# A change to a kernel

A Trainium2 kernel in Tile. Each change is traced through the code before it is run; then its result is given, and at the end why.

## The inputs

From the reference program:

~~~python
D_MODEL = 2048
BATCH = 1
SEQ = 256
DEPTH = 2
N_A_LAYERS = DEPTH // 2
N_B_LAYERS = DEPTH - N_A_LAYERS
NSA_HEADS = 16
NSA_KV_HEADS = 4
NSA_GROUP = NSA_HEADS // NSA_KV_HEADS
NSA_HEAD_DIM = D_MODEL // NSA_HEADS
CMP_BLOCK = 32
CMP_STRIDE = 16
CMP_HIDDEN = 4 * NSA_HEAD_DIM
SEL_BLOCK = 64
SEL_TOPK = 16
WINDOW = 512
FORCE_SCORE = 1.0e4
NSA_IN_COLS = NSA_HEADS * NSA_HEAD_DIM + 6 * NSA_KV_HEADS * NSA_HEAD_DIM + 3 * NSA_HEADS
DIFF_HEADS = 16
DIFF_KV_HEADS = 4
DIFF_GROUP = DIFF_HEADS // DIFF_KV_HEADS
DIFF_HEAD_DIM = D_MODEL // (2 * DIFF_HEADS)
DIFF_KV_COLS = DIFF_KV_HEADS * 2 * DIFF_HEAD_DIM * 2
D_FF = 4 * D_MODEL
ROPE_THETA = 500000.0
ROPE_FRACTION = 4
Q_BLOCK = 128
NORM_EPS = 1e-6
kernel_name = "yoco_nsa_diffattn_hybrid"
_drawn_inputs = setup_inputs
def setup_inputs(seed: int = 0) -> dict:
    key = jax.random.key(seed)
    ks = jax.random.split(key, 20)
    f32 = jnp.float32
    nrm = lambda k, shape, s: jax.random.normal(k, shape, f32) * s
    dk, d = NSA_HEAD_DIM, DIFF_HEAD_DIM
    return {
        "x": nrm(ks[0], (BATCH, SEQ, D_MODEL), 1.0),
        "attn_norm_g": 1.0 + nrm(ks[1], (DEPTH, D_MODEL), 0.02),
        "mlp_norm_g": 1.0 + nrm(ks[2], (DEPTH, D_MODEL), 0.02),
        "final_norm_g": 1.0 + nrm(ks[3], (D_MODEL,), 0.02),
        "nsa_w_in": nrm(ks[4], (N_A_LAYERS, D_MODEL, NSA_IN_COLS), D_MODEL ** -0.5),
        "nsa_cmp_pos": nrm(ks[5], (N_A_LAYERS, 2, CMP_BLOCK, dk), 0.1),
        "nsa_cmp_w1": nrm(ks[6], (N_A_LAYERS, 2, CMP_BLOCK * dk, CMP_HIDDEN), (CMP_BLOCK * dk) ** -0.5),
        "nsa_cmp_w2": nrm(ks[7], (N_A_LAYERS, 2, CMP_HIDDEN, dk), CMP_HIDDEN ** -0.5),
        "nsa_w_out": nrm(ks[8], (N_A_LAYERS, D_MODEL, D_MODEL), D_MODEL ** -0.5),
        "kv_norm_g": 1.0 + nrm(ks[9], (D_MODEL,), 0.02),
        "kv_w_shared": nrm(ks[10], (D_MODEL, DIFF_KV_COLS), D_MODEL ** -0.5),
        "diff_w_q": nrm(ks[11], (N_B_LAYERS, D_MODEL, 2 * DIFF_HEADS * d), D_MODEL ** -0.5),
        "diff_lambda": nrm(ks[12], (N_B_LAYERS, 4, d), 0.1),
        "diff_subln_g": 1.0 + nrm(ks[13], (N_B_LAYERS, 2 * d), 0.02),
        "diff_w_out": nrm(ks[14], (N_B_LAYERS, DIFF_HEADS * 2 * d, D_MODEL), D_MODEL ** -0.5),
        "mlp_w_up": nrm(ks[15], (DEPTH, D_MODEL, D_FF), D_MODEL ** -0.5),
        "mlp_w_down": nrm(ks[16], (DEPTH, D_FF, D_MODEL), D_FF ** -0.5),
    }
def setup_inputs(seed=0):
    import zlib
    import numpy as np
    out = dict(_drawn_inputs(seed))
    spreads = {}
    factors = {'attn_norm_g': 6.256, 'final_norm_g': 2.935, 'kv_norm_g': 6.159, 'diff_subln_g': 7.152}
    for name, (base, spread) in spreads.items():
        noise = np.random.default_rng([zlib.crc32(name.encode()), seed]).standard_normal(out[name].shape)
        drawn = base * np.exp(spread * noise) if base else spread * noise
        out[name] = __import__('jax').numpy.asarray(drawn.astype(out[name].dtype))
    for name, factor in factors.items():
        out[name] = (out[name] * factor).astype(out[name].dtype)
    return out
~~~

## The kernel

This version passes the check below.

~~~python
import heapq
import math
from contextlib import ExitStack
import concourse.bass as bass
import concourse.tile as tile
from concourse import mybir
from concourse._compat import with_exitstack
F32 = mybir.dt.float32
F32R = mybir.dt.float32r
AF = mybir.ActivationFunctionType
ALU = mybir.AluOpType
AX = mybir.AxisListType
P = 128
S = 256
D = 2048
NH = 16
DFF = 8192
EPS = 1e-6
NEG = -3.0e38
FLOOR = -1.0e38
WAIT_Q, WAIT_S, WAIT_P, WAIT_D, WAIT_O = 2.5, 9.0, 5.0, 7.5, 4.0
LAMBDA_INIT = 0.8 - 0.6 * math.exp(-0.3 * 1)
@with_exitstack
def kernel_body(
    ctx: ExitStack,
    tc: tile.TileContext,
    x_in: bass.AP,
    attn_norm_g: bass.AP,
    mlp_norm_g: bass.AP,
    final_norm_g: bass.AP,
    nsa_w_in: bass.AP,
    nsa_cmp_pos: bass.AP,
    nsa_cmp_w1: bass.AP,
    nsa_cmp_w2: bass.AP,
    nsa_w_out: bass.AP,
    kv_norm_g: bass.AP,
    kv_w_shared: bass.AP,
    diff_w_q: bass.AP,
    diff_lambda: bass.AP,
    diff_subln_g: bass.AP,
    diff_w_out: bass.AP,
    mlp_w_up: bass.AP,
    mlp_w_down: bass.AP,
    consts: bass.AP,
    out: bass.AP,
):
    nc = tc.nc
    cp = ctx.enter_context(tc.tile_pool(name="cp", bufs=1))
    sb = ctx.enter_context(tc.tile_pool(name="sb", bufs=2))
    pp = ctx.enter_context(tc.tile_pool(name="pp", bufs=2, space=bass.MemoryType.PSUM))
    uid = [0]
    def name(s):
        uid[0] += 1
        return f"{s}_{uid[0]}"
    BUFS = dict(raw=4, wh=4, wl=4, big=4, kv=4, q=3, qth=2, qtl=2, sa=2, sbt=2,
                psh=1, psl=1, pwh=1, pwl=1,
                ss=2, rs=2, rb=1, nrs=1, mx=3, den=3, sq=2)
    def T(shape, tag, dt=F32):
        return sb.tile(shape, dt, tag=tag, name=name(tag), bufs=BUFS[tag])
    PB = dict(acc=4, tp=4)
    def PT(tag):
        return pp.tile([P, 512], F32, tag=tag, name=name(tag), bufs=PB[tag])
    clock = [0.0]
    tasks = []
    seq = [0]
    class Task:
        def __init__(self, gen):
            self.gen = gen
            self.done = False
    def put(task, delay):
        seq[0] += 1
        heapq.heappush(tasks, (clock[0] + delay, seq[0], task))
    def spawn(gen, delay=0.0):
        task = Task(gen)
        put(task, delay)
        return task
    def step():
        _, _, task = heapq.heappop(tasks)
        try:
            put(task, next(task.gen))
        except StopIteration:
            task.done = True
    def tick():
        while tasks and tasks[0][0] <= clock[0]:
            step()
    def drain(*todo):
        for task in todo:
            while not task.done:
                clock[0] = max(clock[0], tasks[0][0])
                step()
    class Slots:
        def __init__(self, n):
            self.n = n
        def take(self):
            while self.n == 0:
                yield 0.3
            self.n -= 1
        def give(self):
            self.n += 1
    s_q, s_s, s_p, s_o = Slots(2), Slots(2), Slots(1), Slots(1)
    def mm(o, l, r, start, stop, shared=False):
        nc.tensor.matmul(o, lhsT=l, rhs=r, start=start, stop=stop, skip_group_check=shared)
        clock[0] += max(o.shape[-1], 256) / 2400.0
    def transpose(o, i, idn):
        nc.tensor.transpose(o, i, idn)
        clock[0] += 0.11
    def mm3(o, lh, ll, rh, rl, start, stop):
        mm(o, lh, rh, start, False)
        mm(o, lh, rl, False, False)
        mm(o, ll, rh, False, stop)
    def split(h, l, src, scale=None):
        if scale is None:
            nc.scalar.activation(h, src, AF.Copy)
            nc.vector.tensor_tensor(l, src, h.bitcast(F32), ALU.subtract)
        else:
            nc.scalar.activation(h, src, AF.Copy, scale=scale)
            nc.vector.scalar_tensor_tensor(l, src, scale, h.bitcast(F32), ALU.mult, ALU.subtract)
    cst = cp.tile([P, 640], F32, name="cst")
    ident = cst[:, 0:128]
    cmask = cst[:, 128:384]
    vmask = cst[:, 384:448]
    cosA = cst[:, 448:512].rearrange("p (t r) -> p t r", t=2)
    sinA = cst[:, 512:576].rearrange("p (t r) -> p t r", t=2)
    cosB = cst[:, 576:608].rearrange("p (t r) -> p t r", t=2)
    sinB = cst[:, 608:640].rearrange("p (t r) -> p t r", t=2)
    nc.scalar.dma_start(ident, consts[:, 0:128])
    x = [cp.tile([P, 2, 512], F32, name=f"x{c}") for c in range(4)]
    xv = x_in[0].rearrange("(t p) c -> p t c", p=P)
    grow_a = T([32, P], "psh")
    nc.scalar.dma_start(grow_a, attn_norm_g.rearrange("l (k p) -> (l k) p", p=P))
    nc.scalar.dma_start(cst[:, 128:640], consts[:, 128:640])
    grow = T([P, P], "psl")
    nc.vector.memset(grow, 0.0)
    nc.gpsimd.dma_start(grow[0:32, :], mlp_norm_g.rearrange("l (k p) -> (l k) p", p=P))
    nc.gpsimd.dma_start(grow[32:48, :], kv_norm_g.rearrange("(k p) -> k p", p=P))
    nc.gpsimd.dma_start(grow[48:49, :], diff_subln_g)
    nc.gpsimd.dma_start(grow[64:128, :], nsa_cmp_pos[0].rearrange("j l d -> (j l) d"))
    gates = cp.tile([P, 2, 48], F32, name="gates")
    gcol = cp.tile([P, 32], F32, name="gcol")
    gcol2 = cp.tile([P, P], F32, name="gcol2")
    pcol = gcol2[:, 64:128]
    lnh = cp.tile([P, 2], F32, name="lnh")
    nc.gpsimd.memset(lnh, -0.5)
    def g_attn(layer, k):
        return gcol[:, layer * 16 + k:layer * 16 + k + 1]
    def g_mlp(layer, k):
        return gcol2[:, layer * 16 + k:layer * 16 + k + 1]
    def g_kv(k):
        return gcol2[:, 32 + k:33 + k]
    plan = []
    def add_units(w, rows, c0):
        for r in rows:
            plan.append(w[r * 512:(r + 1) * 512, c0:c0 + 512])
    win = nsa_w_in[0]
    for c in (4, 5):
        add_units(win, range(4), c * 512)
    order_c = [(6, 0, 0), (7, 0, 4), (8, 1, 0), (9, 1, 4)]
    for c, j, u0 in order_c:
        for u in range(4):
            add_units(win, [u], c * 512)
            add_units(nsa_cmp_w1[0, j], [u0 + u], 0)
    for c in range(4):
        add_units(win, range(4), c * 512)
    def out_order():
        return ([(c, g) for c in (0, 1) for g in range(3)] + [(0, 3), (1, 3)]
                + [(c, g) for c in (2, 3) for g in range(4)])
    for c, g in out_order():
        add_units(nsa_w_out[0], [g], c * 512)
    def mlp_plan(layer):
        for G in range(4):
            for c in range(4):
                add_units(mlp_w_up[layer], range(4), G * 2048 + c * 512)
            for c in range(4):
                add_units(mlp_w_down[layer], range(4 * G, 4 * G + 4), c * 512)
    mlp_plan(0)
    for c in range(2):
        add_units(kv_w_shared, range(4), c * 512)
    for c in range(4):
        add_units(diff_w_q[0], range(4), c * 512)
    for c, g in out_order():
        add_units(diff_w_out[0], [g], c * 512)
    mlp_plan(1)
    raws = {}
    units = {}
    pos = dict(raw=0, split=0, use=0)
    def issue_raw():
        i = pos["raw"]
        if i >= len(plan):
            return
        pos["raw"] += 1
        hv = []
        for hf in range(2):
            r = T([P, 2, 512], "raw")
            nc.sync.dma_start(r, plan[i][hf * 256:(hf + 1) * 256].rearrange("(k p) c -> p k c", p=P))
            hv.append(r)
        raws[i] = hv
    def issue_split():
        i = pos["split"]
        if i >= len(plan):
            return
        pos["split"] += 1
        us = []
        for r in raws.pop(i):
            h = T([P, 2, 512], "wh", F32R)
            l = T([P, 2, 512], "wl", F32R)
            split(h, l, r)
            us.append((h, l))
        units[i] = us
    def advance():
        with tc.high_priority():
            while pos["raw"] < min(len(plan), pos["use"] + 4):
                issue_raw()
            while pos["split"] < min(len(plan), pos["use"] + 2):
                issue_split()
    def next_unit():
        advance()
        i = pos["use"]
        pos["use"] += 1
        return units.pop(i)
    def unit_mm(us, ps, lhs, start, stop):
        for kk in range(4):
            wh, wl = us[kk // 2]
            h, l = lhs(kk)
            for t in range(2):
                ts = slice(t * P, (t + 1) * P)
                mm3(ps[t], h[:, ts], l[:, ts], wh[:, kk % 2, :], wl[:, kk % 2, :],
                    start and kk == 0, stop and kk == 3)
            tick()
    def new_stats():
        return T([P, 2, 4], "ss"), T([P, 2], "rs")
    def stat_chunk(ss, c):
        for t in range(2):
            junk = T([P, 512], "sa")
            nc.scalar.activation(junk, x[c][:, t, :], AF.Square, accum_out=ss[:, t, c:c + 1])
    def finish_stats(ss, rs):
        nc.vector.tensor_reduce(rs, ss, AX.X, ALU.add)
        nc.vector.tensor_scalar(rs, rs, 1.0 / D, EPS, ALU.mult, ALU.add)
        nc.gpsimd.tensor_tensor(rs, rs, lnh, ALU.pow)
    def xt_chunk(c, sets):
        for pr in range(2):
            if pr:
                yield 0.8
            tp = PT("tp")
            for kk in range(2):
                k = pr * 2 + kk
                for t in range(2):
                    transpose(tp[:, kk * 256 + t * P:kk * 256 + (t + 1) * P],
                                        x[c][:, t, k * P:(k + 1) * P], ident)
            for gf, th, tl in sets:
                for kk in range(2):
                    k = c * 4 + pr * 2 + kk
                    split(th[:, k, :], tl[:, k, :], tp[:, kk * 256:(kk + 1) * 256], gf(k))
    def new_xt():
        return T([P, 16, 256], "big", F32R), T([P, 16, 256], "big", F32R)
    def rope(dst, src, n, rot, ct, stb):
        h = rot // 2
        sv = src.rearrange("p t (n d) -> p t n d", n=n)
        dv = dst.rearrange("p t (n d) -> p t n d", n=n)
        b = T([P, 2, n, rot], "rb")
        for t in range(2):
            nc.gpsimd.tensor_tensor(b[:, t, :, 0:h], sv[:, t, :, h:rot],
                                    stb[:, t, None, 0:h].to_broadcast([P, n, h]), ALU.mult)
            nc.gpsimd.tensor_tensor(b[:, t, :, h:rot], sv[:, t, :, 0:h],
                                    stb[:, t, None, h:rot].to_broadcast([P, n, h]), ALU.mult)
        rv = dv[:, :, :, 0:rot]
        nc.gpsimd.tensor_tensor(rv, sv[:, :, :, 0:rot], ct[:, :, None, :].to_broadcast([P, 2, n, rot]), ALU.mult)
        nc.gpsimd.tensor_tensor(rv, rv, b, ALU.add)
    def evac_tok(ps, rs):
        o = T([P, 2, 512], "q")
        for t in range(2):
            nc.scalar.activation(o[:, t, :], ps[t], AF.Copy, scale=rs[:, t:t + 1])
        return o
    def transpose_k(src, th, tl):
        for pr in range(2):
            if pr:
                yield 0.8
            tp = PT("tp")
            for hh in range(2):
                for t in range(2):
                    h = pr * 2 + hh
                    transpose(tp[:, hh * 256 + t * P:hh * 256 + (t + 1) * P],
                              src[:, t, h * P:(h + 1) * P], ident)
            hs = slice(2 * pr, 2 * pr + 2)
            split(th[:, hs], tl[:, hs], tp.rearrange("p (h t q) -> p h t q", h=2, t=2))
    def split_v(ps, rs, vh, vl):
        for t in range(2):
            split(vh[:, t, :], vl[:, t, :], ps[t], rs[:, t:t + 1])
    def new_kv(*shape):
        return T([P, *shape], "kv", F32R)
    ctx.enter_context(tc.manual_schedule(engines={mybir.EngineType.PE}))
    for c in range(4):
        with tc.high_priority():
            nc.sync.dma_start(x[c], xv[:, :, c * 512:(c + 1) * 512])
        if c < 2:
            with tc.high_priority():
                issue_raw()
    tp = PT("tp")
    transpose(tp[:, 0:32], grow_a, ident[0:32, 0:32])
    nc.vector.tensor_copy(gcol, tp[:, 0:32])
    gsub = cp.tile([P, 1], F32, name="gsub")
    def late_columns():
        tp = PT("tp")
        transpose(tp[:, 0:128], grow, ident)
        nc.vector.tensor_copy(gcol2, tp[:, 0:128])
        nc.vector.tensor_scalar(gsub, gcol2[:, 48:49], 1.0 - LAMBDA_INIT, None, ALU.mult)
        yield 0.0
    ss, rs = new_stats()
    xh, xl = new_xt()
    xts = [spawn(xt_chunk(c, [(lambda k: g_attn(0, k), xh, xl)]), 0.001 * c) for c in range(4)]
    drain(xts[0])
    nrs = T([P, 2], "nrs")
    spawn(late_columns(), 10.0)
    gw = T([P, 16, 48], "q")
    def xlhs(xh, xl, base):
        return lambda kk: (xh[:, base + kk, :], xl[:, base + kk, :])
    def proj(xh, xl, between=None, before=None):
        ps = [PT("acc"), PT("acc")]
        for u in range(4):
            if before is not None:
                drain(before[u])
                tick()
            unit_mm(next_unit(), ps, xlhs(xh, xl, 4 * u), u == 0, u == 3)
            if between is not None:
                between(u)
        return ps
    def make_X(tok, X, j):
        yield 2.0
        ya = [T([P, 16, 4, 15], "q") for _ in range(2)]
        for pr in range(2):
            if pr:
                yield 1.5
            tp = PT("tp")
            for hh in range(2):
                for t in range(2):
                    h = pr * 2 + hh
                    transpose(tp[:, hh * 256 + t * P:hh * 256 + (t + 1) * P],
                                        tok[:, t, h * P:(h + 1) * P], ident)
            tv = tp.rearrange("p (h q) -> p h q", h=2)
            for a in range(2):
                src = tv[:, :, 16 * a:16 * a + 240].rearrange("p h (n b) -> p b h n", b=16)
                pb = pcol[:, j * 32 + 16 * a:j * 32 + 16 * a + 16]
                nc.vector.tensor_tensor(ya[a][:, :, 2 * pr:2 * pr + 2, :], src,
                                        pb[:, :, None, None].to_broadcast([P, 16, 2, 15]), ALU.add)
        for a in range(2):
            split(X[:, 16 * a:16 * a + 16, 0:60], X[:, 16 * a:16 * a + 16, 60:120],
                  ya[a].rearrange("p b h n -> p b (h n)"))
    def load_gw():
        nc.gpsimd.dma_start(gw, win[:, 5120:5168].rearrange("(k p) c -> p k c", p=P))
        yield 0.0
    spawn(load_gw(), 8.0)
    X, tX = [], []
    for j in range(2):
        ps = proj(xh, xl, before=None if j else xts)
        if j == 0:
            for c in range(4):
                stat_chunk(ss, c)
            finish_stats(ss, rs)
            nc.vector.tensor_scalar(nrs, rs, -1.0, None, ALU.mult)
        tok = evac_tok(ps, rs)
        X.append(T([P, 32, 120], "big", F32R))
        tX.append(spawn(make_X(tok, X[j], j)))
    gwp = [T([P, 8, 96], tag, F32R) for tag in ("wh", "wl")]
    for i in range(2):
        split(gwp[i][:, :, 0:48], gwp[i][:, :, 48:96], gw[:, 8 * i:8 * i + 8, :])
    def make_gates():
        ps = PT("tp")
        for k in range(16):
            w = gwp[k // 8][:, k % 8, :]
            mm(ps[0:96, 0:256], w, xh[:, k, :], k == 0, False)
            mm(ps[0:96, 0:256], w, xl[:, k, :], False, k == 15)
        z = T([96, 256], "psh")
        nc.scalar.activation(z, ps[0:96, 0:256], AF.Copy)
        yield 1.0
        tp = PT("tp")
        for t in range(2):
            transpose(tp[:, t * 96:(t + 1) * 96], z[:, t * P:(t + 1) * P], ident[0:96, 0:96])
        tv = tp[:, 0:192].rearrange("p (t c) -> p t c", t=2)
        nc.scalar.activation(gates, tv[:, :, 48:96], AF.Copy)
        nc.vector.tensor_tensor(gates, gates, tv[:, :, 0:48], ALU.add)
        for t in range(2):
            nc.scalar.activation(gates[:, t, :], gates[:, t, :], AF.Exp, scale=nrs[:, t:t + 1])
        nc.vector.tensor_scalar(gates, gates, 1.0, None, ALU.add)
        nc.vector.reciprocal(gates, gates)
    tG = spawn(make_gates())
    drain(tG)
    w2t = T([P, 2, 4, P], "q")
    w2 = [w2t[:, j] for j in range(2)]
    for j in range(2):
        nc.gpsimd.dma_start(w2[j], nsa_cmp_w2[0, j].rearrange("(k p) d -> p k d", p=P))
    kch = cp.tile([P, P], F32R, name="kch")
    kcl = cp.tile([P, P], F32R, name="kcl")
    vch = cp.tile([P, 4, P], F32R, name="vch")
    vcl = cp.tile([P, 4, P], F32R, name="vcl")
    def cmp_units(j, cps, first):
        def f(u):
            drain(tX[j])
            us = next_unit()
            for kk in range(4):
                l = first * 4 + u * 4 + kk
                wh, wl = us[kk // 2]
                mm(cps[0:120, :], X[j][:, l, :], wh[:, kk % 2, :], l == 0, False)
                mm(cps[0:120, :], X[j][:, l, :], wl[:, kk % 2, :], False, l == 31)
                tick()
        return f
    def compress_tail(cps, j):
        hs = T([120, 512], "sa")
        nc.scalar.activation(hs, cps[0:120, :], AF.Copy)
        yield 1.5
        tp = PT("tp")
        for k in range(4):
            transpose(tp[:, k * 120:(k + 1) * 120], hs[:, k * P:(k + 1) * P],
                                ident[0:120, 0:120])
        tv = tp[:, 0:480].rearrange("p (k c) -> p k c", k=4)
        u = T([P, 4, 60], "pwh")
        v = T([P, 4, 60], "pwl")
        nc.scalar.activation(v, tv[:, :, 60:120], AF.Copy)
        nc.vector.tensor_tensor(u, tv[:, :, 0:60], v, ALU.add)
        nc.gpsimd.tensor_tensor(v, u, u, ALU.mult)
        nc.vector.tensor_scalar(v, v, 0.044715, 1.0, ALU.mult, ALU.add)
        nc.gpsimd.tensor_tensor(v, v, u, ALU.mult)
        nc.scalar.activation(v, v, AF.Tanh, scale=math.sqrt(2.0 / math.pi))
        nc.vector.tensor_scalar(v, v, 1.0, None, ALU.add)
        gel = T([P, 4, 4, 32], "psh")
        nc.vector.memset(gel, 0.0)
        nc.gpsimd.tensor_tensor(gel.rearrange("p k h n -> p (k h) n")[:, :, 0:15],
                                u.rearrange("p k (h n) -> p (k h) n", n=15),
                                v.rearrange("p k (h n) -> p (k h) n", n=15), ALU.mult)
        yield 8.0
        if j == 0:
            tp = PT("tp")
            for k in range(4):
                mm(tp[:, 0:128], w2[0][:, k, :], gel[:, k].rearrange("p h n -> p (h n)"), k == 0, k == 3)
            split(kch, kcl, tp[:, 0:128], half)
        else:
            tp = PT("tp")
            for h in range(4):
                gv = T([P, 4, 4, 32], "sa")
                nc.gpsimd.tensor_copy(gv, gel[:, :, h, None, :].to_broadcast([P, 4, 4, 32]))
                for k in range(4):
                    mm(tp[:, h * P:(h + 1) * P], gv[:, k].rearrange("p r n -> p (r n)"),
                       w2[1][:, k, :], k == 0, k == 3)
            split(vch.rearrange("p h d -> p (h d)"), vcl.rearrange("p h d -> p (h d)"), tp, half)
    half = cp.tile([P, 1], F32, name="half")
    nc.gpsimd.memset(half, 0.5)
    def project_k(ps, th, tl):
        t_ = evac_tok(ps, rs)
        rope(t_, t_, 4, 32, cosA, sinA)
        yield 6.0
        yield from transpose_k(t_, th, tl)
    ready = []
    kkh, kkl = new_kv(4, 4, P), new_kv(4, 4, P)
    vvh, vvl = new_kv(2, 2, 512), new_kv(2, 2, 512)
    for j in range(2):
        cps = PT("acc")
        ps = proj(xh, xl, cmp_units(j, cps, 0))
        ready.append(spawn(project_k(ps, kkh[:, :, j::2, :], kkl[:, :, j::2, :])))
        tick()
        ps = proj(xh, xl, cmp_units(j, cps, 4))
        split_v(ps, rs, vvh[:, j], vvl[:, j])
        ready.append(spawn(compress_tail(cps, j)))
        tick()
    oth, otl = T([P, 16, 256], "big", F32R), T([P, 16, 256], "big", F32R)
    scA = 128 ** -0.5
    def nsa_head(hd, qr, qo):
        g, i = hd // 4, hd % 4
        yield from s_q.take()
        tp = PT("tp")
        for s_, src in ((0, qr), (2, qo)):
            for t in range(2):
                transpose(tp[:, (s_ + t) * P:(s_ + t + 1) * P], src[:, t, i * P:(i + 1) * P], ident)
        qh = T([P, 4, P], "qth", F32R)
        ql = T([P, 4, P], "qtl", F32R)
        split(qh.rearrange("p a q -> p (a q)"), ql.rearrange("p a q -> p (a q)"), tp)
        yield WAIT_Q
        yield from s_s.take()
        A = PT("tp")
        mm3(A, qh[:, 3, :], ql[:, 3, :], kkh[:, g], kkl[:, g], True, True)
        B = PT("tp")
        mm3(B[:, 0:256], qh[:, 2, :], ql[:, 2, :], kkh[:, g, 0:2], kkl[:, g, 0:2], True, True)
        n = slice(g * 32, (g + 1) * 32)
        mm3(B[:, 256:288], qh[:, 0, :], ql[:, 0, :], kch[:, n], kcl[:, n], True, True)
        mm3(B[:, 288:320], qh[:, 1, :], ql[:, 1, :], kch[:, n], kcl[:, n], True, True)
        s_q.give()
        sA = T([P, 512], "sa")
        sB = T([P, 320], "sbt")
        mx = T([P, 6], "mx")
        den = T([P, 6], "den")
        sv = sA.rearrange("p (a q) -> p a q", a=4)
        Av = A.rearrange("p (a q) -> p a q", a=4)
        cm2 = cmask.rearrange("p (a q) -> p a q", a=2)
        spec = [
            (1, sB[:, 0:128], B[:, 0:128], cmask[:, 128:256], 1),
            (2, sB[:, 128:256], B[:, 128:256], cmask[:, 128:256], 2),
            (0, sB[:, 256:288], B[:, 256:288], vmask[:, 0:32], 0),
            (3, sB[:, 288:320], B[:, 288:320], vmask[:, 32:64], 0),
            (4, sv[:, 0::2, :], Av[:, 0::2, :], cm2, 1),
            (5, sv[:, 1::2, :], Av[:, 1::2, :], cm2, 2),
        ]
        for ix, so, si, mk, _ in spec:
            nc.vector.tensor_tensor_reduce(so, si, mk, 1.0, FLOOR, ALU.add, ALU.max, mx[:, ix:ix + 1])
        nc.vector.tensor_scalar(mx, mx, -scA, None, ALU.mult)
        for ix, so, si, mk, _ in spec:
            nc.scalar.activation(so, so, AF.Exp, bias=mx[:, ix:ix + 1], scale=scA, accum_out=den[:, ix:ix + 1])
        nc.vector.tensor_scalar(den, den, 1e-30, None, ALU.max)
        nc.vector.reciprocal(den, den)
        dv = den.rearrange("p (t b) -> p t b", t=2)
        nc.vector.tensor_tensor(dv, dv, gates[:, :, hd * 3:hd * 3 + 3], ALU.mult)
        for ix, so, si, mk, _ in spec:
            nc.vector.tensor_scalar(so, so, den[:, ix:ix + 1], None, ALU.mult)
        yield WAIT_S
        yield from s_p.take()
        pts = []
        for br, srcs in enumerate((
            (sB[:, 0:128], sA[:, 0:128], sB[:, 160:288], sB[:, 192:320]),
            (sB[:, 128:256], sA[:, 128:256], sA[:, 384:512], sA[:, 256:384]),
        )):
            tp = PT("tp")
            for s_, src in enumerate(srcs):
                transpose(tp[:, s_ * P:(s_ + 1) * P], src, ident)
            ph = T([P, 512], ("psh", "pwh")[br], F32R)
            pl = T([P, 512], ("psl", "pwl")[br], F32R)
            split(ph, pl, tp)
            pts.append((ph, pl))
        s_s.give()
        yield WAIT_P
        o = PT("tp")
        ds = slice(g * P, (g + 1) * P)
        cr = slice(96, 128)
        (ph, pl), (wph, wpl) = pts
        mm3(o[:, 0:256], vvh[:, 0, 0, ds], vvl[:, 0, 0, ds], ph[:, 0:256], pl[:, 0:256], True, False)
        mm3(o[:, 0:256], vch[cr, g, :], vcl[cr, g, :], ph[cr, 256:512], pl[cr, 256:512], False, False)
        mm3(o[:, 0:256], vvh[:, 1, 0, ds], vvl[:, 1, 0, ds], wph[:, 0:256], wpl[:, 0:256], False, False)
        mm3(o[:, 128:256], vvh[:, 1, 1, ds], vvl[:, 1, 1, ds], wph[:, 256:384], wpl[:, 256:384], False, False)
        mm3(o[:, 128:256], vvh[:, 0, 1, ds], vvl[:, 0, 1, ds], wph[:, 384:512], wpl[:, 384:512], False, True)
        s_p.give()
        split(oth[:, hd, :], otl[:, hd, :], o[:, 0:256])
    line = []
    def heads(fn, g, space, *args):
        while len(line) < 4 * g:
            yield 0.5
        for i in range(4):
            line.append(spawn(fn(g * 4 + i, *args)))
            yield space
    for g in range(4):
        ps = proj(xh, xl)
        qr = evac_tok(ps, rs)
        qo = T([P, 2, 512], "q")
        nc.gpsimd.tensor_copy(qo.rearrange("p t (n d) -> p (t n) d", d=128)[:, :, 32:128],
                              qr.rearrange("p t (n d) -> p (t n) d", d=128)[:, :, 32:128])
        rope(qo, qr, 4, 32, cosA, sinA)
        if g == 0:
            drain(*ready)
        spawn(heads(nsa_head, g, 9.5 if g < 3 else 7.0, qr, qo), 7.0)
    def out_proj(oth, otl, sets, ss):
        pss = {}
        done = []
        for c, g in out_order():
            if (c, g) == (0, 3):
                while len(line) < NH:
                    clock[0] = max(clock[0], tasks[0][0])
                    step()
                drain(*line)
                line.clear()
            if c not in pss:
                pss[c] = [PT("acc"), PT("acc")]
            first = g == 0
            unit_mm(next_unit(), pss[c], xlhs(oth, otl, 4 * g), first, g == 3)
            if g == 3:
                for t in range(2):
                    nc.vector.tensor_tensor(x[c][:, t, :], x[c][:, t, :], pss[c][t], ALU.add)
                done.append(spawn(xt_chunk(c, sets()), 2.5))
                stat_chunk(ss, c)
        return done
    def up_unit(us, ps, xh, xl, k0):
        for kk in range(4):
            wh, wl = us[kk // 2]
            h, l = xh[:, k0 + kk, :], xl[:, k0 + kk, :]
            for b in range(4):
                o = ps[b // 2][:, (b % 2) * 256:(b % 2 + 1) * 256]
                bs = slice(b * P, (b + 1) * P)
                sh, sl = wh[:, kk % 2, bs], wl[:, kk % 2, bs]
                first, last = k0 + kk == 0, k0 + kk == 15
                mm(o, sh, h, first and b % 2 == 0, False, True)
                mm(o, sh, l, False, False, True)
                mm(o, sl, h, False, last and b % 2 == 1, True)
            tick()
    def mlp(layer, xh, xl, rs, last_hook, before):
        r2 = T([P, 2], "nrs")
        nc.vector.tensor_tensor(r2, rs, rs, ALU.mult)
        for G in range(4):
            hid = []
            for c in range(4):
                ps = [PT("acc"), PT("acc")]
                for u in range(4):
                    if G == 0 and c == 0:
                        drain(before[u])
                        tick()
                    up_unit(next_unit(), ps, xh, xl, 4 * u)
                r = T([P, 2, 512], "q")
                h = new_kv(2, 2, 512)
                for i in range(2):
                    nc.scalar.activation(r[:, i, :], ps[i], AF.Relu)
                    nc.scalar.activation(h[:, 0, i, :], r[:, i, :], AF.Square)
                    nc.gpsimd.tensor_tensor(r[:, i, :], r[:, i, :], r[:, i, :], ALU.mult)
                    nc.vector.tensor_tensor(h[:, 1, i, :], r[:, i, :], h[:, 0, i, :].bitcast(F32), ALU.subtract)
                hid.append(h.rearrange("p s i (b q) -> p s (i b) q", b=2))
            for c in range(4):
                ps = [PT("acc"), PT("acc")]
                for u in range(4):
                    unit_mm(next_unit(), ps, xlhs(hid[u][:, 0], hid[u][:, 1], 0), u == 0, u == 3)
                for t in range(2):
                    nc.vector.scalar_tensor_tensor(x[c][:, t, :], ps[t], r2[:, t:t + 1], x[c][:, t, :],
                                                   ALU.mult, ALU.add)
                if G == 3:
                    last_hook(c)
    ss, rs2 = new_stats()
    box = {}
    def sets_mlp(layer):
        def f():
            if "xt" not in box:
                box["xt"] = new_xt()
            return [(lambda k: g_mlp(layer, k), box["xt"][0], box["xt"][1])]
        return f
    done = out_proj(oth, otl, sets_mlp(0), ss)
    finish_stats(ss, rs2)
    mxh, mxl = box.pop("xt")
    ssd, rsd = new_stats()
    def hook0(c):
        if "kv" not in box:
            box["kv"] = new_xt()
            box["dq"] = new_xt()
        xts.append(spawn(xt_chunk(c, [(g_kv, *box["kv"]), (lambda k: g_attn(1, k), *box["dq"])]), 2.5))
        stat_chunk(ssd, c)
    xts = []
    mlp(0, mxh, mxl, rs2, hook0, done)
    finish_stats(ssd, rsd)
    lamt = T([P, 256], "sbt")
    nc.gpsimd.dma_start(lamt, diff_lambda.rearrange("b f d -> b (f d)").to_broadcast([P, 256]))
    lv = lamt.rearrange("p (a b d) -> p a b d", a=2, b=2)
    lp = T([P, 2, 64], "pwl")
    nc.vector.tensor_tensor(lp, lv[:, :, 0, :], lv[:, :, 1, :], ALU.mult)
    lam2 = cp.tile([P, 2], F32, name="lam2")
    nlam = cp.tile([P, 1], F32, name="nlam")
    nc.vector.tensor_reduce(lam2, lp, AX.X, ALU.add)
    nc.scalar.activation(lam2, lam2, AF.Exp)
    nc.vector.tensor_tensor(nlam, lam2[:, 1:2], lam2[:, 0:1], ALU.subtract)
    nc.vector.tensor_scalar(nlam, nlam, -LAMBDA_INIT, None, ALU.add)
    kxh, kxl = box.pop("kv")
    dxh, dxl = box.pop("dq")
    ps = proj(kxh, kxl, before=xts)
    t_ = evac_tok(ps, rsd)
    rope(t_, t_, 8, 16, cosB, sinB)
    dk, dv = new_kv(2, 4, 2, P), new_kv(2, 2, 512)
    ready = [spawn(transpose_k(t_, dk[:, 0], dk[:, 1]), 6.0)]
    dkh, dkl = (dk[:, i].rearrange("p h t q -> p h (t q)") for i in range(2))
    ps = proj(kxh, kxl)
    dvh, dvl = dv[:, 0], dv[:, 1]
    split_v(ps, rsd, dvh, dvl)
    oth, otl = T([P, 16, 256], "big", F32R), T([P, 16, 256], "big", F32R)
    scB = 64 ** -0.5
    def diff_head(hd, qr):
        g, i = hd // 4, hd % 4
        yield from s_q.take()
        tp = PT("tp")
        for t in range(2):
            transpose(tp[:, t * P:(t + 1) * P], qr[:, t, i * P:(i + 1) * P], ident)
        qh = T([P, 2, P], "qth", F32R)
        ql = T([P, 2, P], "qtl", F32R)
        split(qh.rearrange("p a q -> p (a q)"), ql.rearrange("p a q -> p (a q)"), tp[:, 0:256])
        yield WAIT_Q
        yield from s_s.take()
        e = []
        mx = T([P, 4], "mx")
        den = T([P, 4], "den")
        for cc in range(2):
            r = slice(cc * 64, cc * 64 + 64)
            A = PT("tp")
            mm3(A[:, 0:256], qh[r, 1, :], ql[r, 1, :], dkh[r, g, :], dkl[r, g, :], True, True)
            mm3(A[:, 256:384], qh[r, 0, :], ql[r, 0, :], dkh[r, g, 0:128], dkl[r, g, 0:128], True, True)
            s_ = T([P, 384], ("sa", "sbt")[cc])
            e.append(s_)
            for lo, hi, mk, t in ((0, 256, cmask, 1), (256, 384, cmask[:, 128:256], 0)):
                ix = t * 2 + cc
                nc.vector.tensor_tensor_reduce(s_[:, lo:hi], A[:, lo:hi], mk, 1.0, FLOOR, ALU.add, ALU.max,
                                               mx[:, ix:ix + 1])
        s_q.give()
        nc.vector.tensor_scalar(mx, mx, -scB, None, ALU.mult)
        for cc in range(2):
            for lo, hi, t in ((0, 256, 1), (256, 384, 0)):
                ix = t * 2 + cc
                nc.scalar.activation(e[cc][:, lo:hi], e[cc][:, lo:hi], AF.Exp, bias=mx[:, ix:ix + 1], scale=scB,
                                     accum_out=den[:, ix:ix + 1])
        nc.vector.tensor_scalar(den, den, 1e-30, None, ALU.max)
        nc.vector.reciprocal(den, den)
        dn = den.rearrange("p (t c) -> p t c", c=2)
        nc.vector.tensor_scalar(dn[:, :, 1], dn[:, :, 1], nlam, None, ALU.mult)
        for lo, hi, t in ((0, 256, 1), (256, 384, 0)):
            nc.vector.tensor_scalar(e[1][:, lo:hi], e[1][:, lo:hi], den[:, t * 2 + 1:t * 2 + 2], None, ALU.mult)
            nc.vector.scalar_tensor_tensor(e[0][:, lo:hi], e[0][:, lo:hi], den[:, t * 2:t * 2 + 1],
                                           e[1][:, lo:hi], ALU.mult, ALU.add)
        yield WAIT_D
        yield from s_p.take()
        tp = PT("tp")
        for s_, lo in ((0, 256), (1, 0), (2, 128)):
            transpose(tp[:, s_ * P:(s_ + 1) * P], e[0][:, lo:lo + 128], ident)
        ph = T([P, 384], "psh", F32R)
        pl = T([P, 384], "psl", F32R)
        split(ph, pl, tp[:, 0:384])
        s_s.give()
        yield WAIT_P
        yield from s_o.take()
        o = PT("tp")
        ds = slice(g * P, (g + 1) * P)
        mm3(o[:, 0:128], ph[:, 0:128], pl[:, 0:128], dvh[:, 0, ds], dvl[:, 0, ds], True, True)
        mm3(o[:, 128:256], ph[:, 128:256], pl[:, 128:256], dvh[:, 0, ds], dvl[:, 0, ds], True, False)
        mm3(o[:, 128:256], ph[:, 256:384], pl[:, 256:384], dvh[:, 1, ds], dvl[:, 1, ds], False, True)
        s_p.give()
        sq = T([P, 2], "sq")
        for t in range(2):
            junk = T([P, P], "pwh")
            nc.scalar.activation(junk, o[:, t * P:(t + 1) * P], AF.Square, accum_out=sq[:, t:t + 1])
        nc.vector.tensor_scalar(sq, sq, 1.0 / 128, EPS, ALU.mult, ALU.add)
        nc.gpsimd.tensor_tensor(sq, sq, lnh, ALU.pow)
        ob = T([P, 2, P], "pwl")
        for t in range(2):
            nc.vector.tensor_scalar(ob[:, t, :], o[:, t * P:(t + 1) * P], sq[:, t:t + 1], None, ALU.mult)
        yield WAIT_O
        tp = PT("tp")
        for t in range(2):
            transpose(tp[:, t * P:(t + 1) * P], ob[:, t, :], ident)
        s_o.give()
        split(oth[:, hd, :], otl[:, hd, :], tp[:, 0:256], gsub)
    for g in range(4):
        ps = proj(dxh, dxl)
        qr = evac_tok(ps, rsd)
        rope(qr, qr, 8, 16, cosB, sinB)
        if g == 0:
            drain(*ready)
        spawn(heads(diff_head, g, 8.0 if g < 3 else 6.0, qr), 5.0)
    ss, rs3 = new_stats()
    done = out_proj(oth, otl, sets_mlp(1), ss)
    finish_stats(ss, rs3)
    mxh, mxl = box.pop("xt")
    ssf, rsf = new_stats()
    fg = T([P, D], "big")
    nc.gpsimd.dma_start(fg, final_norm_g.rearrange("(o c) -> o c", o=1).to_broadcast([P, D]))
    xg = T([P, 4, 2, 512], "big")
    def hookf(c):
        stat_chunk(ssf, c)
        for t in range(2):
            nc.gpsimd.tensor_tensor(xg[:, c, t, :], x[c][:, t, :], fg[:, c * 512:(c + 1) * 512], ALU.mult)
    mlp(1, mxh, mxl, rs3, hookf, done)
    finish_stats(ssf, rsf)
    ov = out[0].rearrange("(t p) c -> p t c", p=P)
    for c in range(4):
        for t in range(2):
            nc.vector.tensor_scalar(xg[:, c, t, :], xg[:, c, t, :], rsf[:, t:t + 1], None, ALU.mult)
        nc.sync.dma_start(ov[:, :, c * 512:(c + 1) * 512], xg[:, c])
_INS = ['x', 'attn_norm_g', 'mlp_norm_g', 'final_norm_g', 'nsa_w_in', 'nsa_cmp_pos', 'nsa_cmp_w1',
        'nsa_cmp_w2', 'nsa_w_out', 'kv_norm_g', 'kv_w_shared', 'diff_w_q', 'diff_lambda',
        'diff_subln_g', 'diff_w_out', 'mlp_w_up', 'mlp_w_down']
_OUTS = [((1, 256, 2048), 'float32')]
def _consts():
    import numpy as np
    c = np.zeros((128, 640), np.float32)
    p = np.arange(128)
    c[:, 0:128] = np.eye(128, dtype=np.float32)
    c[:, 256:384] = np.where(p[None, :] <= p[:, None], 0.0, NEG)
    n = np.arange(32)
    for t in range(2):
        ok = (n[None, :] < 15) & (16 * n[None, :] + 31 <= (t * 128 + p)[:, None])
        c[:, 384 + 32 * t:416 + 32 * t] = np.where(ok, 0.0, NEG)
    def tables(head_dim, o):
        rot = head_dim // 4
        h = rot // 2
        e = (np.arange(0, rot, 2, dtype=np.float32) / np.float32(rot)).astype(np.float32)
        inv = (np.float32(1.0) / np.power(np.float32(500000.0), e)).astype(np.float32)
        ang = np.arange(S, dtype=np.float32)[:, None] * inv[None, :]
        cos, sin = np.cos(ang).astype(np.float32), np.sin(ang).astype(np.float32)
        for t in range(2):
            r = slice(t * 128, (t + 1) * 128)
            c[:, o + t * rot:o + t * rot + h] = cos[r]
            c[:, o + t * rot + h:o + (t + 1) * rot] = cos[r]
            b = o + 2 * rot + t * rot
            c[:, b:b + h] = -sin[r]
            c[:, b + h:b + rot] = sin[r]
    tables(128, 448)
    tables(64, 576)
    return c
def kernel(**inputs):
    import numpy as _np
    import concourse.bacc as _bacc
    import concourse.tile as _tile
    from concourse import mybir as _mybir
    from concourse.bass_utils import run_bass_kernel_spmd as _run
    nc = _bacc.Bacc("TRN2", target_bir_lowering=False, num_devices=1)
    arrays, args = {}, []
    given = {name: _np.ascontiguousarray(inputs[name]) for name in _INS}
    given["consts"] = _consts()
    for name, a in given.items():
        arrays[f"in_{name}_dram"] = a
        args.append(nc.dram_tensor(f"in_{name}_dram", a.shape, _mybir.dt.from_np(a.dtype), kind="ExternalInput").ap())
    for i, (shape, dtype) in enumerate(_OUTS):
        dt = _mybir.dt.from_np(_np.dtype(dtype))
        args.append(nc.dram_tensor(f"out_{i}_dram", shape, dt, kind="ExternalOutput").ap())
    with _tile.TileContext(nc) as tc:
        kernel_body(tc, *args)
    r = _run(nc, [arrays], core_ids=[0])
    got = tuple(r.results[0][f"out_{i}_dram"] for i in range(len(_OUTS)))
    return got[0]
~~~

## The check

Each version is built for the chip and then run in the instruction-level simulator with its race detector on. The run must end, and the outputs must be finite and agree with the reference within bounds. A version can fail by a data race, a semaphore race, a deadlock, NaN or inf, wrong values, a read of memory that it has not written, or a refusal by the build. The simulator fills memory that was never written with NaN and refuses most reads of bytes that still belong to an earlier tile. Tile gives a tile its slot at its first write; tiles of one tag take their slots in the order in which the code first writes them, while other ready work may be reordered; a deadlock over slots is found when the kernel is built. The race detector takes semaphore waits and drains, with what follows from them, as order. Queue order serves between TensorE's matmuls and transposes, except in the row-tile case below; on another engine it does not order a compute instruction's write after an earlier compute instruction's read, whatever the distance. It also counts as data races, when nothing orders them, two engines on one PSUM bank and 32-partition quadrant, reads included; two matmuls from different row tiles of one tiling mode into one bank and quadrant; and two Pool instructions in which different Q7 cores both read or both write the same 16 partitions, the cores being counted from each operand's start partition. A wait on an engine's compute instruction covers its earlier compute instructions. Most reads of SBUF or PSUM bytes last written under another tensor's name are refused, padding included.

## Change 1, to the kernel above

~~~diff
--- before.py
+++ after.py
@@ -18,7 +18,8 @@
 EPS = 1e-6
 NEG = -3.0e38
 FLOOR = -1.0e38
-WAIT_Q, WAIT_S, WAIT_P, WAIT_D, WAIT_O = 2.5, 9.0, 5.0, 7.5, 4.0
+WAIT_Q, WAIT_S, WAIT_P, WAIT_D, WAIT_O = 4.0, 12.0, 6.0, 9.0, 5.0
+SPACE_A, SPACE_B, DELAY_A, DELAY_B = 10.0, 8.5, 7.0, 6.0
 LAMBDA_INIT = 0.8 - 0.6 * math.exp(-0.3 * 1)
 @with_exitstack
 def kernel_body(
@@ -115,6 +116,7 @@
         else:
             nc.scalar.activation(h, src, AF.Copy, scale=scale)
             nc.vector.scalar_tensor_tensor(l, src, scale, h.bitcast(F32), ALU.mult, ALU.subtract)
+    ctx.enter_context(tc.manual_schedule(engines={mybir.EngineType.PE, mybir.EngineType.SP}))
     cst = cp.tile([P, 640], F32, name="cst")
     ident = cst[:, 0:128]
     cmask = cst[:, 128:384]
@@ -141,6 +143,8 @@
     pcol = gcol2[:, 64:128]
     lnh = cp.tile([P, 2], F32, name="lnh")
     nc.gpsimd.memset(lnh, -0.5)
+    warm = cp.tile([P, 2], F32, name="warm")
+    nc.scalar.activation(warm, lnh, AF.Exp)
     def g_attn(layer, k):
         return gcol[:, layer * 16 + k:layer * 16 + k + 1]
     def g_mlp(layer, k):
@@ -162,8 +166,7 @@
     for c in range(4):
         add_units(win, range(4), c * 512)
     def out_order():
-        return ([(c, g) for c in (0, 1) for g in range(3)] + [(0, 3), (1, 3)]
-                + [(c, g) for c in (2, 3) for g in range(4)])
+        return [(c, g) for c in range(4) for g in range(3)] + [(c, 3) for c in range(4)]
     for c, g in out_order():
         add_units(nsa_w_out[0], [g], c * 512)
     def mlp_plan(layer):
@@ -287,12 +290,10 @@
             split(vh[:, t, :], vl[:, t, :], ps[t], rs[:, t:t + 1])
     def new_kv(*shape):
         return T([P, *shape], "kv", F32R)
-    ctx.enter_context(tc.manual_schedule(engines={mybir.EngineType.PE}))
-    for c in range(4):
-        with tc.high_priority():
+    with tc.high_priority():
+        for c in range(4):
             nc.sync.dma_start(x[c], xv[:, :, c * 512:(c + 1) * 512])
-        if c < 2:
-            with tc.high_priority():
+            if c < 2:
                 issue_raw()
     tp = PT("tp")
     transpose(tp[:, 0:32], grow_a, ident[0:32, 0:32])
@@ -345,7 +346,7 @@
             split(X[:, 16 * a:16 * a + 16, 0:60], X[:, 16 * a:16 * a + 16, 60:120],
                   ya[a].rearrange("p b h n -> p b (h n)"))
     def load_gw():
-        nc.gpsimd.dma_start(gw, win[:, 5120:5168].rearrange("(k p) c -> p k c", p=P))
+        nc.sync.dma_start(gw, win[:, 5120:5168].rearrange("(k p) c -> p k c", p=P))
         yield 0.0
     spawn(load_gw(), 8.0)
     X, tX = [], []
@@ -545,14 +546,15 @@
         ps = proj(xh, xl)
         qr = evac_tok(ps, rs)
         qo = T([P, 2, 512], "q")
-        nc.gpsimd.tensor_copy(qo.rearrange("p t (n d) -> p (t n) d", d=128)[:, :, 32:128],
-                              qr.rearrange("p t (n d) -> p (t n) d", d=128)[:, :, 32:128])
+        for t in range(2):
+            nc.scalar.activation(qo[:, t].rearrange("p (n d) -> p n d", d=128)[:, :, 32:128],
+                                 ps[t].rearrange("p (n d) -> p n d", d=128)[:, :, 32:128],
+                                 AF.Copy, scale=rs[:, t:t + 1])
         rope(qo, qr, 4, 32, cosA, sinA)
         if g == 0:
             drain(*ready)
-        spawn(heads(nsa_head, g, 9.5 if g < 3 else 7.0, qr, qo), 7.0)
+        spawn(heads(nsa_head, g, SPACE_A, qr, qo), DELAY_A)
     def out_proj(oth, otl, sets, ss):
-        pss = {}
         done = []
         for c, g in out_order():
             if (c, g) == (0, 3):
@@ -561,13 +563,13 @@
                     step()
                 drain(*line)
                 line.clear()
-            if c not in pss:
-                pss[c] = [PT("acc"), PT("acc")]
-            first = g == 0
-            unit_mm(next_unit(), pss[c], xlhs(oth, otl, 4 * g), first, g == 3)
+            if g in (0, 3):
+                ps = [PT("acc"), PT("acc")]
+            unit_mm(next_unit(), ps, xlhs(oth, otl, 4 * g), g in (0, 3), g in (2, 3))
+            if g in (2, 3):
+                for t in range(2):
+                    nc.vector.tensor_tensor(x[c][:, t, :], x[c][:, t, :], ps[t], ALU.add)
             if g == 3:
-                for t in range(2):
-                    nc.vector.tensor_tensor(x[c][:, t, :], x[c][:, t, :], pss[c][t], ALU.add)
                 done.append(spawn(xt_chunk(c, sets()), 2.5))
                 stat_chunk(ss, c)
         return done
@@ -736,7 +738,7 @@
         rope(qr, qr, 8, 16, cosB, sinB)
         if g == 0:
             drain(*ready)
-        spawn(heads(diff_head, g, 8.0 if g < 3 else 6.0, qr), 5.0)
+        spawn(heads(diff_head, g, SPACE_B, qr), DELAY_B)
     ss, rs3 = new_stats()
     done = out_proj(oth, otl, sets_mlp(1), ss)
     finish_stats(ss, rs3)
~~~

### Trace

**Step 1, the diff in order.**
- The constants: `WAIT_Q, WAIT_S, WAIT_P, WAIT_D, WAIT_O` become 4, 12, 6, 9, 5; `SPACE_A/B`, `DELAY_A/B` are new.
- `manual_schedule` moves up and adds SP.
- `warm`, 8 bytes in `cp`, is written by an ACT `Exp` of `lnh`.
- `out_order` becomes (c, 0..2) for four c, then (c, 3).
- The x loads share one `high_priority` block.
- `load_gw` moves to the SP queue.
- `qo` columns 32:128 come from PSUM `acc` through ACT instead of from `qr` on Pool.
- The heads of both layers get new spacing, and those of the second layer a new delay.
- `out_proj` allocates `ps` at g 0 and 3, and adds to `x` at g 2 and 3.

**Step 2, space.** Bytes per partition:
- `raw`, `wh`, `wl`: 49152. `big`: 65536. `kv`: 32768. `q`: 12288.
- `qth` and `qtl`: 8192. `sa`: 4096. `sbt`: 3072. The four p tags: 8192.
- Small tags: 1440. `cp` with `warm`: about 25280.

The sum is 210016 against about 212,800 usable. It fits.

**Step 3, `warm`.** Who writes `lnh` first? `nc.gpsimd.memset(lnh, -0.5)` stands just above, all of [P, 2]. Input and output are fp32 in SBUF, which ACT may use. Nobody reads `warm`.

**Step 4, SP in code order.** Can the fixed order lock up?
- With `use`=u, raws run to u+3 and splits to u+1. `raw` has 4 slots, two per unit, so raw u+3 waits for split u+1. Split u+1 waits for the `wh` slots of unit u-1, whose matmuls are already in the code.
- First trip: raws 0 to 3, with raw 2 waiting for split 0, an ACT/DVE instruction that is not on SP. A middle trip is the same.
- At the end `if i >= len(plan)` and the `min` stop the loop, and the output DMAs follow.
- `gw` lands near clock 8, inside `proj` j=0, before `tok` takes a `q` slot. Nothing ahead of it on SP needs `gw`.

No cycle appears.

**Step 5, `qo` from PSUM.** `ps[t]` is [P, 512] fp32, the view is [P, 4, 96], and ACT reads PSUM legally. `rope` fills columns 0:32 from `qr`. Every byte is written. Does `qo` hold `acc` too long? `q` has 3 slots: qr0, qo0, qr1, then qo1 waits for qr0, whose last reader is head 3's transposes. Those come during `proj` 2, which uses the other `acc` pair. qo3 waits for head 11's transposes, and its `acc` pair is wanted only at c=1. PE order allows it.

**Step 6, `out_proj` arithmetic.** c=0: g=0 allocates and starts, g=1 continues, g=2 stops and adds to x. Then (0,3) allocates, starts, stops and adds. The x sum is whole for each c before `xt_chunk` and `stat_chunk`. `plan` uses the same `out_order()`, so the weights match. Two tiles per c against 4 `acc` slots is enough.

**Step 7, who writes `oth` before it is read?** `out_proj` drains the heads only at `if (c, g) == (0, 3)`. The third unit, (0,2), reads `oth[:, 8..11]`. Those are written by the last line of `nsa_head`, whose position in the code depends on `clock`. Nothing but timing puts heads 8 to 11 ahead, so the new waits have to be counted.

Costs: a unit is 24 matmuls of 0.213, so 5.12, and a `proj` is 20.5. `tick` comes every 1.28. A head costs 0.44 + 1.6 + 0.88 + 1.6 = 4.52. Its waits are now 4 + 12 + 6 = 22, so a head takes at least 26.5, and about 29 with tick slips. Before, it was 16.5 + 4.5, about 24 with slips.

**Step 8, running the clock from the end of `proj` 0 (t=0).**
- Heads 0 to 3 start near 7.8, 18.7, 29.6 and 40.4. Spacing is 10 plus about 0.9 of slip.
- `while len(line) < 4 * g` holds generator 1 until head 3 exists, so head 4 starts near 41 and head 7 near 74.
- `proj` 2 ends near 63. Generator 2 wakes at 70 and waits for head 7. Heads 8, 9, 10 and 11 start near 74.5, 85.5, 96.5 and 107.
- `proj` 3 ends after 61.4 of projection plus about 40 of head work, near 101.
- Reading head 11 in unit (0,2), kk=3, comes after a further 14.1 of projection. Total 75.5 plus about 52 of head work gives near 127.
- Head 11 writes `oth[:, 11, :]` near 107 + 29 = 136. With the smallest slips everywhere it is still about 131.

The same reckoning with the old numbers gives about 131 for the write and 130.6 for the read. So the old version sat at the edge, within this estimate's error. The change adds 5.5 of wait per head and 0.5 per spacing, with nothing that delays unit (0,2). Head 11 is thus traced after its reader.

**Step 9, is head 10 safe?** It starts near 96.5 and writes near 125, with its read near 125 as well, so it is uncertain. Heads 8 and 9 finish near 104 to 115, in time. Slots cannot speed head 11 up, since `s_q`, `s_s` and `s_p` only add delay.

**Step 10, the second layer.** Waits are 4+9+6+5 = 24, work is 3.0, spacing 8.5. Head 11 starts near 91.6 and writes near 120. Unit (0,2), kk=3, reads near 111. The previous numbers gave 111 against 112. The same fault lies here.

**Step 11, what does the early read do?** The matmul on `oth[:, 11, :]` is traced before the split that writes it, so no dependency on that write exists. `oth` got its slot with head 0's write, in a `big` slot that earlier held `X`, which covers 15360 of 16384 bytes. Block 11 begins at byte 11264 and ends at 12288, so its bytes last belonged to that earlier tile. The simulator refuses such a read. The later write is ordered after the matmul, so no race is reported first.

**Step 12, weighing.** The new SP order, `warm`, the PSUM read for `qo` and the split accumulation all close. The decisive place is unit (0,2) of the first `out_proj`, which has no drain in front of it while the heads were made slower. The clock sum is an estimate with a few microseconds of error against a gap of roughly 4 to 9. The forecast is a refused read of `oth` bytes not yet written under its name.

Verdict before the run: it reads memory that it has not written, or goes out of bounds (chance of passing: 23 in 100).

### Result

The version read memory that it had not written, or went out of bounds.

~~~text
RuntimeError: Attempt to read data for sbuf tensor big_328_1612 (id: 313) accessed memory that's potentially conflicting with
  - big_64_368 (line 60, id: 68)
~~~

## Trying a fix

Steps 7 to 11 found it: big_64_368, made at line 60, is by count of names the first X, whose slot oth took; so big_328_1612 is likely oth, read too early. The repair makes each unit of c = 0 wait for its own four heads, in both layers.

~~~diff
--- before.py
+++ after.py
@@ -558,10 +558,11 @@
         done = []
         for c, g in out_order():
-            if (c, g) == (0, 3):
-                while len(line) < NH:
+            if c == 0:
+                while len(line) < 4 * g + 4:
                     clock[0] = max(clock[0], tasks[0][0])
                     step()
-                drain(*line)
-                line.clear()
+                drain(*line[4 * g:4 * g + 4])
+                if g == 3:
+                    line.clear()
             if g in (0, 3):
                 ps = [PT("acc"), PT("acc")]
~~~

Heads 4g to 4g+3 are traced through their last split before any matmul of unit (0, g), and c = 1 to 3 follow with g up to 2 already covered; (0,3) covers the rest. No tile is added. The drain only moves head work earlier in TensorE order; heads take tp slots, while the unit's acc pair stays separate. What remains is a later fault in the second layer that this stop hid. Chance of passing: 88 in 100.

The patched version passed the check.

The run confirms that the shared `out_proj` passes in both layers once each unit of `c == 0` waits for its four heads. It does not show which head was late, and it was not made on a chip. The patch cures the fault; it gives up overlap of late heads with unit (0,2). Two more places to mend rest on the clock alone: `spawn(load_gw(), 8.0)` and `spawn(late_columns(), 10.0)` have no drain before their readers.

## Why change 1 failed

The deciding rule comes from the task: the simulator refuses most reads of bytes that still belong to an earlier tile. By data dependence Tile orders a matmul's read of a tile only behind writes of that tile already traced. In the first passing kernel (0,2) was also third, with no drain before it; only shorter waits and spacing protected it.

A chip would be harmed (not run): by the code, the matmul would multiply leftover data.

The trace in hindsight. The forecast was right, by the real cause. Step 7 decided it, finding that `oth` blocks 8 to 11 are guarded by timing alone; step 11 fitted the tile overlap. One figure of step 8 is false: for the old numbers it takes the 5.5 of wait off 136 but leaves out the shorter spacing. Nine gaps of 0.5 bring the old write from 131 to about 126, ahead of the read at 130.6, which agrees with the pass; the old version was not at the edge by this reckoning. Step 4 is slightly off too: `load_gw` is spawned at about clock 2.3, so it runs near 10.3, still inside `proj` j=0. Steps 8 to 10 otherwise rest on estimated slips. Counting the names through the spawned tasks makes the first layer's `oth` the 328th, so the failing run settles that a first-layer head came too late, not which one. The second-layer fault of step 10 was never reached; the patched version drains there too, since `out_proj` is shared.

To carry over. Where generator tasks on a simulated clock write a tile, check for an explicit drain before each reader whenever waits, spacing or unit order change; here timing alone had kept the writers ahead.
